# Four-block transformer with adaptive norms, mixed attention branches and gated feed-forwards

A Trainium2 kernel in Tile, and a series of changes to it. Each change is traced through the code, then its result is given.

The kernel keeps eight feature-major tiles `x` of 128 by 256 in SBUF and passes them through feed-forward, mixer and cross-attention phases. Weights stream in over `nc.sync`, are split into high and low float32r parts by ScalarE and VectorE, and meet the activations in three TensorE products per block that accumulate in PSUM banks. Inside the phases other than `ffn`, `weave` steps a main generator and its branch threads in turn, so Python decides the order in which instructions are written; Tile derives semaphores and slot waits from the tile accesses. The modulation rows `mod[layer][i]` are built column by column by `ada_tile` on VectorE and completed by `ada_finish`. In the first two layers `between` paces that work inside `ffn`, and `spread` paces it inside `mixer`.

## The inputs

The reference program's inputs, by name, type and shape:

~~~text
x: float32 [1, 256, 1024]
c: float32 [1, 1024]
positions: int32 [1, 256]
ada_w: float32 [2, 1024, 9216]
ada_b: float32 [2, 9216]
ffn1_norm: float32 [2, 1024]
ffn1_w_in: float32 [2, 1024, 5632]
ffn1_w_out: float32 [2, 2816, 1024]
mix_norm: float32 [2, 1024]
mix_w_in: float32 [2, 1024, 3088]
q_norm: float32 [2, 64]
k_norm: float32 [2, 64]
conv_w: float32 [2, 31, 256]
conv_b: float32 [2, 256]
conv_norm_g: float32 [2, 256]
conv_norm_b: float32 [2, 256]
gla_gate_w: float32 [2, 16, 256]
gla_gate_b: float32 [2, 256]
gla_out_norm: float32 [2, 64]
mix_w_out: float32 [2, 1024, 1024]
ffn2_norm: float32 [2, 1024]
ffn2_w_in: float32 [2, 1024, 5632]
ffn2_w_out: float32 [2, 2816, 1024]
mem_2: float32 [1, 256, 1024]
positions_2: int32 [1, 256]
norm_mix_2: float32 [2, 1024]
norm_x_2: float32 [2, 1024]
norm_mem_2: float32 [2, 1024]
x_wq_2: float32 [2, 1024, 512]
x_wkv_2: float32 [2, 1024, 1024]
x_q_norm_2: float32 [2, 128]
x_k_norm_2: float32 [2, 128]
x_wo_2: float32 [2, 512, 1024]
norm_ffn_2: float32 [2, 1024]
ffn_w_in_2: float32 [2, 1024, 5632]
ffn_w_out_2: float32 [2, 2816, 1024]
ev_w_in_2: float32 [1, 1024, 3080]
ev_conv_qkv_2: float32 [1, 4, 1536]
ev_a_log_2: float32 [1, 4]
ev_dt_bias_2: float32 [1, 4]
ev_o_norm_2: float32 [1, 128]
ev_conv_b_w_2: float32 [1, 4, 512]
ev_conv_b_b_2: float32 [1, 512]
ev_gate_a_w_2: float32 [1, 8, 64, 64]
ev_gate_a_b_2: float32 [1, 512]
ev_gate_x_w_2: float32 [1, 8, 64, 64]
ev_gate_x_b_2: float32 [1, 512]
ev_lru_l_2: float32 [1, 512]
ev_w_out_2: float32 [1, 1024, 1024]
od_w_in_2: float32 [1, 1024, 1952]
od_c_q_norm_2: float32 [1, 64]
od_c_k_norm_2: float32 [1, 64]
od_lam_q1_2: float32 [1, 64]
od_lam_k1_2: float32 [1, 64]
od_lam_q2_2: float32 [1, 64]
od_lam_k2_2: float32 [1, 64]
od_c_sub_norm_2: float32 [1, 128]
od_q_lat_norm_2: float32 [1, 256]
od_w_uq_2: float32 [1, 256, 384]
od_kv_lat_norm_2: float32 [1, 128]
od_w_ukv_2: float32 [1, 128, 768]
od_d_q_norm_2: float32 [1, 96]
od_d_k_norm_2: float32 [1, 96]
od_w_out_2: float32 [1, 1024, 1024]
~~~

## The kernel

This version passes the check below. Parts that the changes do not touch are left out, as marked.

~~~python
import math
from collections import defaultdict
from contextlib import ExitStack, contextmanager
import numpy as np
import concourse.bass as bass
import concourse.tile as tile
from concourse import mybir
F32 = mybir.dt.float32
F32R = mybir.dt.float32r
BF16 = mybir.dt.bfloat16
I32 = mybir.dt.int32
AF = mybir.ActivationFunctionType
ALU = mybir.AluOpType
AX = mybir.AxisListType
PSUM = bass.MemoryType.PSUM
P = 128
S = 256
D = 1024
NK = D // P
FF = 2816
NF = FF // P
PIECE = 8
PPT = 1
EPS = 1e-6
NEG = -1e30
EXPS, SILUS, GELUS = 6, 18, 11
TABLE_SETS = {AF.Exp: EXPS, AF.Ln: EXPS, AF.Silu: SILUS, AF.Tanh: SILUS, AF.Sin: SILUS, AF.Gelu_apprx_tanh: GELUS}
N_TILES = 550
GRAIN = 3
BANKS = {"pj": 4, "sc": 2, "ms": 2}
def _ceil(a, b):
    return -(-a // b)
def _fm(a):
    return a.reshape(-1, P).T
def _two(a):
    return np.tile(a, 2).reshape(P, 1)
def _rows(a):
    return np.tile(a.reshape(1, -1), (P, 1))
def _taps(a):
    t, c = a.shape
    return a.T.reshape(c // P, P, t).transpose(1, 0, 2).reshape(P, -1)
def _col96(a):
    out = np.zeros((P, 1), a.dtype)
    out[:96, 0] = a
    return out
COLS = (
# ... lines 47 to 63 left out
COL_AT = {}
# ... lines 65 to 68 left out
N_COLS = _at
# ... lines 70 to 116 left out
CONSTS = _constants()
def _pack_block(inp, desc, out):
    if desc is None:
        return
    name, layer, row, pieces = desc
    w = inp[name][layer]
    for to, frm, width in pieces:
        out[:, to : to + width] = w[row : row + P, frm : frm + width]
class Thread:
    def __init__(self, gen):
        self.gen, self.done, self.value = gen, False, None
    def step(self):
        try:
            next(self.gen)
        except StopIteration as e:
            self.done, self.value = True, e.value
        return self.done
class Kernel:
    def __init__(self, ctx, tc, aps):
# ... lines 136 to 140 left out
        pool = lambda name, bufs, **kw: ctx.enter_context(tc.tile_pool(name=name, bufs=bufs, **kw))
# ... lines 142 to 155 left out
    def t(self, pool, shape, dtype, tag, bufs=None):
        self.uid += 1
        kw = {} if bufs is None else {"bufs": bufs}
        return pool.tile(shape, dtype, tag=tag, name=f"{tag}_{self.uid}", **kw)
    def w(self, tag, shape=(P, S), dtype=F32, bufs=None):
        if bufs is None:
            bufs = 2
            if tuple(shape) == (P, S) and dtype == F32:
                tag, bufs = "s", self.shorts
        return self.t(self.ph, list(shape), dtype, tag, bufs)
    def spare(self, i):
        return self.t(self.hm, [P, S], F32, f"m{'hl'[i // 8]}{i % 8}")
    def bank(self, tag="ms"):
        self.live[tag] += 1
        return self.t(self.pps, [P, 512], F32, tag, BANKS[tag])
    def free(self, n=1, tag="pj"):
        self.live[tag] -= n
    def room(self, n=1, tag="pj"):
        for _ in range(200):
            if self.live[tag] + n <= BANKS[tag]:
                break
            yield
    @contextmanager
    def phase(self, name, shorts=14):
        old = self.ph
        self.live = dict.fromkeys(BANKS, 0)
        self.shorts = shorts
        with self.tc.tile_pool(name=name, bufs=1, reuse_waits="tile") as p:
            self.ph = p
            yield
        self.ph = old
    def col(self, name, i=0, n=None):
        at, width = COL_AT[name]
        return self.cols[:, at + i : at + (width if n is None else i + n)]
    def const(self, name):
        return self.cst[name]
    def load_consts(self, group, pool, dtype=None):
        values, at = CONSTS[group]
        c = self.t(pool, list(values.shape), F32, "c_" + group, 1)
        self.nc.sync.dma_start(c, self.aps["consts_" + group])
        if dtype is not None:
            b = self.t(self.cp, list(values.shape), dtype, "b_" + group)
            self.nc.vector.tensor_copy(b, c)
            c = b
        return {k: c[:, a : a + n] for k, (a, n) in at.items()}
    def order_after(self, ins, names):
        dep = mybir.DependencyInfo(mybir.DependencyClass.NoSync, mybir.DependencyReason.DATA)
        for n in names:
            self.tc.add_manual_dep(ins, n, dep, reason="table set")
    def tables(self, which):
        if which == self.table_set:
            return
        nc = self.nc
        load = mybir.InstLoadActFuncSet(name=nc.get_next_instruction_name(), act_func_set_id=which, ins=[], outs=[])
        nc.scalar.add_instruction(load)
        self.order_after(load, self.table_users or ([self.table_load] if self.table_load else []))
        self.table_set, self.table_load, self.table_users = which, load.name, []
    def act(self, out, in_, func, **kw):
        assert TABLE_SETS[func] == self.table_set, (func, self.table_set)
        ins = self.nc.scalar.activation(out, in_, func, **kw).ins
        self.order_after(ins, [self.table_load])
        self.table_users.append(ins.name)
    def hold(self, which):
        while self.table_set != which or self.switching:
            yield
        self.holds += 1
    def release(self):
        self.holds -= 1
    def switch(self, which):
        self.switching = True
        while self.holds:
            yield
        self.switching = False
        self.tables(which)
    def setup(self):
        nc, cp = self.nc, self.cp
        self.cols = self.t(cp, [P, N_COLS], F32, "cols")
        nc.sync.dma_start(self.cols, self.aps["cols"])
        self.eps = self.t(cp, [P, 1], F32, "eps")
        nc.vector.memset(self.eps, EPS)
        self.ones = self.t(cp, [P, P], F32, "ones")
        nc.vector.memset(self.ones, 1.0)
    def load_fm(self, name, pool, tag, bufs=None):
        out = []
        for k in range(NK):
            x = self.t(pool, [P, S], F32, f"{tag}{k}", bufs)
            self.nc.sync.dma_start(x, self.aps[name][k * P : (k + 1) * P])
            out.append(x)
        return out
    def _piece(self):
        nc = self.nc
        q = self.npiece % PPT
        if q == 0:
            assert self.npiece // PPT < N_TILES
            self.raw = self.t(self.rawp, [P, PPT, PIECE * P], F32, "raw")
            nc.sync.dma_start(self.raw, self.aps["wstream"][self.npiece // PPT].rearrange("p (a b) -> p a b", a=PPT))
        wh = self.t(self.wp, [P, PIECE * P], F32R, "wh")
        wl = self.t(self.wp, [P, PIECE * P], F32R, "wl")
        src = self.raw[:, q, :]
        a = nc.scalar.activation(wh, src, AF.Copy).ins
        b = nc.vector.tensor_tensor(wl, src, wh, op=ALU.subtract).ins
        if self.pins:
            self.order_after(a, self.pins[:1])
            self.order_after(b, self.pins[1:])
        self.npiece += 1
        self.ready.append((wh, wl))
    def block(self, name, layer, row, col, n=1):
        if self.nblk % PIECE + n > PIECE:
            pad = PIECE - self.nblk % PIECE
            self.order += [None] * pad
            self.nblk += pad
        i = self.nblk
        while self.npiece * PIECE < min(i + n + 2 * PIECE, N_TILES * PPT * PIECE):
            self._piece()
        for j in range(n):
            self.order.append((name, layer, row, ((0, col + j * P, P),) if isinstance(col, int) else col))
        self.nblk += n
        wh, wl = self.ready[i // PIECE]
        o = (i % PIECE) * P
        return wh[:, o : o + n * P], wl[:, o : o + n * P]
    def mm(self, out, lhsT, rhs, start=True, stop=True):
        self.nc.tensor.matmul(out, lhsT, rhs, start=start, stop=stop, skip_group_check=True)
    def mm3(self, out, a, b, start, stop):
        self.mm(out, a[0], b[0], start, False)
        self.mm(out, a[0], b[1], False, False) if a[0].shape[1] == P else self.mm(out, a[1], b[0], False, False)
        self.mm(out, a[1], b[0], False, stop) if a[0].shape[1] == P else self.mm(out, a[0], b[1], False, stop)
    def split(self, src, tag, bufs=2, pool=None):
        hi = self.t(pool or self.ph, [P, S], F32R, tag + "h", bufs)
        lo = self.t(pool or self.ph, [P, S], F32R, tag + "l", bufs)
        self.nc.scalar.activation(hi, src, AF.Copy)
        self.mark = self.nc.vector.tensor_tensor(lo, src, hi, op=ALU.subtract).ins.name
        return hi, lo
    def split_h(self, src, k):
        hi = self.t(self.xs, [P, S], F32R, f"xh{k}")
        lo = self.t(self.xs, [P, S], F32R, f"xl{k}")
        self.nc.scalar.activation(hi, src, AF.Copy)
        self.nc.vector.tensor_tensor(lo, src, hi, op=ALU.subtract)
        return hi, lo
    def weave(self, main, *others):
        self.threads = [Thread(g) for g in others]
        self.others = list(self.threads)
        m = Thread(main)
        while not m.done or self.threads:
            if not m.done:
                m.step()
            for t in list(self.threads):
                if t.step():
                    self.threads.remove(t)
        return m.value
    def start(self, gen):
        t = Thread(gen)
        self.threads.append(t)
        return t
    def join(self, *threads):
        while not all(t.done for t in threads):
            yield
    def g_proj(self, h, name, layer, col, nk=NK, tag="pj"):
        if tag == "pj":
            yield from self.room()
        ps = self.bank(tag)[:, :S]
        for k in range(nk):
            self.mm3(ps, self.block(name, layer, k * P, col), h[k], k == 0, k == nk - 1)
            if k % GRAIN == GRAIN - 1:
                yield
        return ps
    def proj(self, *args, **kw):
        return self.whole(self.g_proj(*args, **kw))
    def whole(self, g):
        while True:
            try:
                next(g)
            except StopIteration as e:
                return e.value
    def g_proj_tok(self, h, name, layer, col, n, nk=NK):
        yield from self.room(2)
        ps = [self.bank("pj")[:, : n * P] for _ in range(2)]
        for k in range(nk):
            wh, wl = self.block(name, layer, k * P, col, n)
            for t in range(2):
                xh, xl = (a[:, t * P : (t + 1) * P] for a in h[k])
                self.mm(ps[t], xh, wh, k == 0, False)
                self.mm(ps[t], xh, wl, False, False)
                self.mm(ps[t], xl, wh, False, k == nk - 1)
                if n == 4 or t:
                    yield
        return ps
    def square(self, x, k):
        nc = self.nc
        sq = self.t(self.np, [P, S], F32, "sq", 3)
        nc.scalar.activation(sq, x, AF.Square)
        if 0 < k < NK - 2:
            s = self.t(self.np, [P, S], F32, "sqa", 2)
            nc.vector.tensor_tensor(s, self.sqs.pop(), sq, op=ALU.add)
            sq = s
        self.sqs.append(sq)
    def stats(self, out=None, units=0):
        nc = self.nc
        ps = self.bank()[:, :S]
        for n, sq in enumerate(self.sqs):
            self.mm(ps, self.ones, sq, n == 0, n == 2)
        self.sqs = []
        for _ in range(units):
            next(self.filler, None)
        self.rs = self.t(self.np, [P, S], F32, "rs", 1) if out is None else out
        self.act(self.rs, ps, AF.Ln, bias=self.eps, scale=1.0 / D)
        self.act(self.rs, self.rs, AF.Exp, scale=-0.5)
        self.pins = (self.table_users[-1],)
# ... lines 363 to 390 left out
    def g_rstd(self, srcs, ones, scale, parts=slice(0, P)):
# ... lines 392 to 400 left out
        for n, sq in enumerate(sqs):
            self.mm(ss[parts], ones, sq[parts], n == 0, n == len(sqs) - 1)
        yield
        r = self.w("rs")
# ... lines 405 to 431 left out
            out.append(o)
        self.free(free)
        return out
    def g_rms(self, ps, ones, scale, gain, parts=slice(0, P), free=0):
        r = yield from self.g_rstd([(ps, parts)], ones, scale, parts)
        out = self.w("rms")
        self.nc.vector.scalar_tensor_tensor(out[parts], ps, gain, r[parts], op0=ALU.mult, op1=ALU.mult)
        self.free(free)
        return out
    def residual(self, ps, x, f, gate):
        y = x[f]
        if gate is None:
            self.nc.vector.tensor_tensor(y, ps, x[f], op=ALU.add)
        else:
            self.nc.vector.scalar_tensor_tensor(y, ps, gate[:, f : f + 1], x[f], op0=ALU.mult, op1=ALU.add)
        if not self.last:
            self.square(y, f)
        return y
    def accumulators(self):
        b = [self.bank("pj") for _ in range(4)]
        return [b[f % 4][:, (f // 4) * S : (f // 4 + 1) * S] for f in range(NK)]
    def g_out(self, o, order, name, layer, x, gate=None, units=0):
        get = lambda k: o[k].value if isinstance(o[k], Thread) else o[k]
        early, late = order[:-1], order[-1]
        acc, todo, fresh = [None] * 4, [[] for _ in range(4)], set(range(4))
        def add(b):
            if acc[b] is None:
                acc[b] = self.bank("pj")
            for k in todo[b]:
                for half in range(2):
                    self.mm3(acc[b][:, half * S : (half + 1) * S], self.block(name, layer, k * P, (b + 4 * half) * P), get(k),
                             b in fresh, False)
                    fresh.discard(b)
            todo[b] = []
        for k in early:
            if isinstance(o[k], Thread):
                yield from self.join(o[k])
            for b in range(4):
                todo[b].append(k)
                if acc[b] is not None or self.live["pj"] < BANKS["pj"]:
                    add(b)
                    yield
        for b in range(4):
            if acc[b] is None:
                yield from self.room()
                add(b)
        if isinstance(o[late], Thread):
            yield from self.join(o[late], *self.others)
        for half in range(2):
            for b in range(4):
                f = b + 4 * half
                out = acc[b][:, half * S : (half + 1) * S]
                self.mm3(out, self.block(name, layer, late * P, f * P), get(late), False, True)
                self.residual(out, x, f, gate)
        self.stats(units=units)
        return x
    def ffn(self, x, wi, wo, layer, gain, shift=None, gate=None, between=None, units=0, last=False):
        nc = self.nc
        with self.phase(f"ffn{self.uid}"):
            acc, hs = None, []
            for j in range(NF):
                if j == 0:
                    h, (pa, pb) = self.whole(self.g_first(x, gain, shift, [(wi, layer, 0), (wi, layer, FF)]))
                    self.tables(SILUS)
                else:
                    pa = self.proj(h, wi, layer, j * P, tag="sc")
                    pb = self.proj(h, wi, layer, FF + j * P, tag="ms")
                sa = self.w("sa")
                self.act(sa, pa, AF.Silu)
                m = self.w("m")
                nc.vector.tensor_tensor(m, pb, sa, op=ALU.mult)
                hs.append(self.split(m, "hs", 4))
                if between is not None:
                    between(j)
                if acc is None:
                    self.live["pj"] = 0
                    acc = self.accumulators()
                if 0 < j:
                    for f in range(NK):
                        self.mm3(acc[f], self.block(wo, layer, (j - 1) * P, f * P), hs[j - 1], j == 1 and f < 4, False)
            self.tables(EXPS)
            self.last = last
            for f in range(NK):
                self.mm3(acc[f], self.block(wo, layer, (NF - 1) * P, f * P), hs[-1], False, True)
                self.residual(acc[f], x, f, gate)
            if not last:
                self.stats(units=units)
        return x
    def ada_tile(self, layer, t):
        nc = self.nc
        raw = self.t(self.adaraw, [P, D], F32, "adaraw", self.ada_bufs)
        nc.sync.dma_start(raw, self.aps["adastream"][layer * 72 + t])
        ins = nc.vector.scalar_tensor_tensor(raw, raw, 1.0, self.cact, op0=ALU.mult, op1=ALU.mult,
                                             accum_out=self.mod[layer][t // 8][:, t % 8 : t % 8 + 1]).ins
        if self.mark:
            self.order_after(ins, [self.mark])
    def ada_finish(self, layer, i):
        nc = self.nc
        m = self.mod[layer][i]
        at = COL_AT[f"ada_b{layer}"][0] + 8 * i
        nc.vector.tensor_tensor(m, m, self.cols[:, at : at + 8], op=ALU.add)
        norm = ("ffn1_norm", "mix_norm", "ffn2_norm")[i // 3]
        if i % 3 == 1:
            nc.vector.scalar_tensor_tensor(m, m, 1.0, self.col(f"{norm}{layer}"), op0=ALU.add, op1=ALU.mult)
        elif i % 3 == 2 and i != 5:
            nc.vector.tensor_scalar(m, m, 0.5, None, op0=ALU.mult)
        return m
    def make_ada(self, rows):
        for layer, i in rows:
            self.mod[layer][i] = self.t(self.adap, [P, 8], F32, f"mod{layer}_{i}")
            for t in range(8 * i, 8 * i + 8):
                self.ada_tile(layer, t)
                if t % 8 == 7:
                    self.ada_finish(layer, i)
                yield
    def g_rope_tables(self, name, inv, pool):
# ... lines 548 to 563 left out
        for c in (c1, c2, c3):
            nc.vector.scalar_tensor_tensor(a, n, -c, a, op0=ALU.mult, op1=ALU.add)
        nc.vector.tensor_scalar(a, a, math.pi, -math.pi, op0=ALU.min, op1=ALU.max)
        yield
        sin, cos = (self.t(pool, [P, S], F32, n) for n in ("sin", "cos"))
# ... lines 569 to 591 left out
    def g_softmax(self, heads, scale, mask, bias=None):
# ... lines 593 to 604 left out
        for sc in scs:
# ... lines 606 to 610 left out
            for t, (a, b) in enumerate(spans):
                nc.vector.tensor_reduce(mx[:, t : t + 1], src[:, a:b], axis=AX.X, op=ALU.max, negate=True)
            nc.vector.tensor_scalar(mx, mx, scale, None, op0=ALU.mult)
            out.append((src, mx))
        yield
        res = []
        for src, mx in out:
            e = self.w("e", (P, width), bufs=self.n_e)
            sm = self.w("sm", (P, 2), bufs=6)
            for t, (a, b) in enumerate(spans):
                self.act(e[:, a:b], src[:, a:b], AF.Exp, bias=mx[:, t : t + 1], scale=scale,
                                     accum_out=sm[:, t : t + 1])
            res.append((e, sm))
        yield
        for e, sm in res:
            nc.vector.reciprocal(sm, sm)
        return res, spans
    def g_weigh(self, ps, spans, vs, po, parts=(slice(0, P),)):
        nc = self.nc
        width = spans[1][1]
        full = width == 512
        order = [(0, 0), (1, 0), (1, 1)] if not full else [(0, 0), (1, 0), (0, 1), (1, 1)]
        ptss = []
        for p in ps:
            pt = self.bank()
            for i, (t, m) in enumerate(order):
                src = p[:, spans[t][0] + m * P : spans[t][0] + (m + 1) * P]
                nc.tensor.transpose(pt[:, i * P : (i + 1) * P], src, self.const("ident"))
            pts = self.w("pts", (P, width), bufs=3)
            nc.scalar.activation(pts, pt[:, :width], AF.Copy)
            ptss.append(pts)
            yield
        po.append(self.bank()[:, :S])
        outs = [po[0][a] for a in parts]
        for v, pts, out in zip(vs, ptss, outs):
            self.mm(out, v[0], pts[:, :S], True, False)
        for v, pts, out in zip(vs, ptss, outs):
            if full:
                self.mm(out, v[1], pts[:, S:512], False, True)
            else:
                self.mm(out[:, P:S], v[1], pts[:, S : S + P], False, True)
        yield
    def g_attend(self, heads, vs, scale, mask, po, parts=(slice(0, P),)):
        res, spans = yield from self.g_softmax(heads, scale, mask)
        for e, sm in res:
            for t, (a, b) in enumerate(spans):
                self.nc.vector.tensor_scalar(e[:, a:b], e[:, a:b], sm[:, t : t + 1], None, op0=ALU.mult)
        yield
        yield from self.g_weigh([e for e, _ in res], spans, vs, po, parts)
    def mixer(self, x, l, rows=()):
        def spread(gen, every):
            for _ in gen:
                for _ in range(every):
                    yield
        with self.phase(f"mix{l}", 20):
            self.n_e = 4
            return self.weave(self.g_mixer(x, l), spread(self.make_ada(rows), 32 // max(1, len(rows))))
    def g_mixer(self, x, l):
        nc = self.nc
        W = "mix_w_in"
        o = [None] * 8
        pad, sr = [], []
        cols = [(W, l, c + i * P) for i in range(2) for c in (1792, 1536)]
        h, ps = yield from self.g_first(x, self.mod[l][4], self.mod[l][3], cols)
        self.tables(SILUS)
        for i in range(2):
            g, a = ps[2 * i], ps[2 * i + 1]
            s = self.w("sg")
            self.act(s, g, AF.Tanh, scale=0.5)
            p = self.w("pad", (P, 30 + S))
            nc.gpsimd.memset(p[:, :30], 0.0)
            nc.vector.scalar_tensor_tensor(p[:, 30:], s, 1.0, a, op0=ALU.add, op1=ALU.mult)
            self.free(2)
            pad.append(p)
        for i in range(2):
            r = yield from self.g_proj(h, W, l, 2816 + i * P)
            s = self.w("sr", bufs=2)
            self.act(s, r, AF.Silu)
            self.free()
            sr.append(s)
        self.tables(EXPS)
        conv = self.start(self.g_conv(pad, l))
        ps = self.bank("pj")
        for k in range(NK):
            c = slice((l * NK + k) * 16, (l * NK + k + 1) * 16)
            self.mm3(ps[:16, :S], (self.smallh[:, c], self.smalll[:, c]), h[k], k == 0, k == NK - 1)
        cg = self.w("cg", bufs=1)
        nc.vector.tensor_copy(cg[:16], ps[:16, :S])
        self.free()
        gates = [self.start(self.g_gla_gate(cg, l, i)) for i in range(2)]
        pv = yield from self.g_proj_tok(h, W, l, 2560, 2)
        vt = []
        for t in range(2):
            v = self.w("cv", bufs=2)
            nc.scalar.activation(v, pv[t], AF.Copy)
            self.free()
            vt.append(v)
        for i in range(2):
            cq = yield from self.g_proj(h, W, l, 2048 + i * P)
            ck = yield from self.g_proj(h, W, l, 2304 + i * P)
            o[6 + i] = self.start(self.g_gla(cq, ck, vt, gates[i], sr[i], l, i))
        pv = yield from self.g_proj_tok(h, W, l, 1024, 4)
        va = []
        for t in range(2):
            v = self.w("va", (P, 512))
            nc.scalar.activation(v, pv[t], AF.Copy)
            self.free()
            va.append(v)
        for i in range(4):
            q = yield from self.g_proj(h, W, l, i * P)
            k = yield from self.g_proj(h, W, l, 512 + i * P)
            o[i] = self.start(self.g_pair(q, k, va, l, i))
        yield from self.join(conv)
        o[4], o[5] = conv.value
        return (yield from self.g_out(o, [6, 7, 4, 5, 0, 1, 2, 3], "mix_w_out", l, x, LazyGate(self, l, 5), units=self.units[l, 1]))
    def g_conv(self, pad, l):
        nc = self.nc
        taps = self.w("taps", (P, 62), bufs=1)
        nc.vector.tensor_scalar(taps, self.col(f"conv_w{l}"), 0.5, None, op0=ALU.mult)
        ns = []
        for i in range(2):
            tap = lambda j: taps[:, 31 * i + j : 31 * i + j + 1]
            y = self.w("cy")
            nc.vector.tensor_scalar(y, pad[i][:, :S], tap(0), self.col(f"conv_b{l}", i, 1), op0=ALU.mult, op1=ALU.add)
            for j in range(1, 31):
                nc.vector.scalar_tensor_tensor(y, pad[i][:, j : j + S], tap(j), y, op0=ALU.mult, op1=ALU.add)
                if j % 3 == 2:
                    yield
            pm = self.bank()[:, :S]
            self.mm(pm, self.const("b64"), y)
            yield
            nc.vector.tensor_tensor(y, y, pm, op=ALU.subtract)
            ns.append((yield from self.g_rms(y, self.const("b64"), 1.0, self.col(f"conv_norm_g{l}", i, 1))))
        out = []
        self.tables(SILUS)
        for i in range(2):
            s = self.w("cs")
            self.act(s, ns[i], AF.Silu, bias=self.col(f"conv_norm_b{l}", i, 1))
            ns[i] = s
        self.tables(EXPS)
        for i in range(2):
            out.append(self.split(ns[i], "ob"))
        yield
        return out
    def g_gla_gate(self, cg, l, i):
        nc = self.nc
        pz = self.bank()[:, :S]
        self.mm(pz, self.gatew[:, l * S + i * P : l * S + (i + 1) * P], cg[:16])
        yield
        gb = self.col(f"gla_gate_b{l}", i, 1)
        z = self.w("gz")
        nc.scalar.activation(z, pz, AF.Abs, bias=gb)
        mn = self.w("gmn")
        nc.vector.tensor_scalar(mn, pz, gb, 0.0, op0=ALU.add, op1=ALU.min)
        self.act(z, z, AF.Exp, scale=-1.0)
        self.act(z, z, AF.Ln, bias=1.0)
        yield
        nc.vector.tensor_tensor(mn, mn, z, op=ALU.subtract)
        G = self.w("gG")
        nc.vector.tensor_tensor_scan(G, self.const("scan"), mn, 0.0, op0=ALU.mult, op1=ALU.add)
        yield
        eG, emG, dG = self.w("geG"), self.w("gemG"), self.w("gdG")
# ... lines 773 to 780 left out
    def g_gla(self, cq, ck, vt, gate, sr, l, i):
        nc = self.nc
        ident = self.const("ident")
        yield from self.join(gate)
        eG, emG, dG = gate.value
        qt, kt, ke = self.w("gqt"), self.w("gkt"), self.w("gke")
# ... lines 787 to 798 left out
        for hh in range(2):
# ... lines 800 to 804 left out
            A = self.w("gA")
# ... lines 806 to 836 left out
    def g_pair(self, pq, pk, va, l, i):
        b64 = self.const("b64")
        q, k = yield from self.g_rms2([pq, pk], [self.col(f"q_norm{l}"), self.col(f"k_norm{l}")], b64, 1.0, 2)
        q, k = yield from self.g_rope([q, k], *self.rope1, self.const("half"))
        r = [slice(64 * n, 64 * n + 64) for n in range(2)]
        po = []
        vs = [[va[t][:, i * P + 64 * n : i * P + 64 * n + 64] for t in range(2)] for n in range(2)]
        yield from self.g_attend([(q[a], k[a]) for a in r], vs, 0.125, self.bf["causal"], po, r)
        return self.split(po[0], "oa", 4)
# ... lines 846 to 863 left out
    def g_memory(self, l):
        self.mem = []
        for k in range(NK):
            m = self.w("memt", bufs=2)
            self.nc.sync.dma_start(m, self.aps["memT"][k * P : (k + 1) * P])
            yield
            self.mem.append(self.normed(m, k, self.col(f"norm_mem{l}"), None, self.rmem, self.hm, "m"))
            yield
    def g_filler(self):
        nc = self.nc
        W = "x_wkv_2"
# ... lines 875 to 900 left out
    def g_keys(self, l):
        for kk in self.keys:
            r = yield from self.g_rstd([(kk, slice(0, P))], self.ones, 1.0 / P)
            self.nc.vector.scalar_tensor_tensor(kk, kk, self.col(f"x_k_norm{l}"), r, op0=ALU.mult, op1=ALU.mult)
            yield
    def cross(self, x, l):
        with self.phase(f"cross{l}", 16):
            self.n_e = 3
            return self.weave(self.g_cross(x, l))
    def g_cross(self, x, l):
        ks, vs = self.keys, self.values
        if l == 0:
            self.start(self.g_memory(1))
        def head(ps, i):
            q = yield from self.g_rms(ps, self.ones, 1.0 / P, self.col(f"x_q_norm{l}"), free=1)
            po = []
            yield from self.g_attend([(q, ks[i])], [[v[:, i * P : (i + 1) * P] for v in vs]], P**-0.5, None, po)
            return self.split(po[0], "xo", 4)
        h, ps = yield from self.g_first(x, self.col(f"norm_x{l}"), None, [("x_wq_2", l, i * P) for i in range(4)])
        o = [self.start(head(p, i)) for i, p in enumerate(ps)]
        return (yield from self.g_out(o, [0, 1, 2, 3], "x_wo_2", l, x, units=self.units[2 + l, 1]))
    def g_conv4(self, ps, taps, bias, y):
        nc = self.nc
# ... lines 924 to 936 left out
    def softplus(self, out, z, shape):
        nc = self.nc
        a, u, v = self.w("spa", shape), self.w("spu", shape), self.w("spv", shape)
        nc.scalar.activation(a, z, AF.Abs)
        self.act(a, a, AF.Exp, scale=-1.0)
        nc.vector.tensor_scalar(u, a, 1.0, None, op0=ALU.add)
        self.act(v, u, AF.Ln)
        nc.vector.tensor_scalar(u, u, -1.0, None, op0=ALU.add)
        nc.vector.tensor_tensor(a, a, u, op=ALU.subtract)
        nc.vector.tensor_tensor(v, v, a, op=ALU.add)
        nc.vector.scalar_tensor_tensor(out, z, 0.0, v, op0=ALU.max, op1=ALU.add)
    def even(self, x):
        with self.phase("even", 18):
            return self.weave(self.g_even(x))
    def g_even(self, x):
        nc = self.nc
        W = "ev_w_in_2"
# ... lines 954 to 971 left out
        def short(ps, n, i):
            y = yield from self.g_conv4(ps, self.col("ev_conv_qkv", 4 * (n + i), 4), None, self.w("c4a", bufs=8))
            yield from self.hold(SILUS)
            self.act(y, y, AF.Silu)
            self.release()
            return y
        def operands(i, first=None):
            out = []
            for j, n in enumerate((0, 4, 8)):
                ps = first[j] if first else (yield from self.g_proj(h, W, 0, (n + i) * P))
                out.append(self.start(short(ps, n, i)))
            return out
        def z(i):
            ps = yield from self.g_proj(h, W, 0, 1536 + i * P)
            sz = self.spare(i)
            self.act(sz, ps, AF.Silu)
            self.free()
            return sz
        def pair(ops, i):
            yield from self.switch(SILUS)
            szs = []
            for n in range(2):
                szs.append((yield from z(i + n)))
            for n in range(2):
                yield from self.join(*ops[n])
            return [[t.value for t in ops[n]] + [szs[n]] for n in range(2)]
        def deltas(ops, i):
            yield from self.room()
            po = {"bank": self.bank("pj"), "fresh": True, "left": 2}
            for n in range(2):
                o[i + n] = self.start(self.g_delta(ops[n], gates, i + n, po))
        a = yield from operands(0, first)
        b = yield from operands(1)
        yield from self.join(gates)
        ops = yield from pair([a, b], 0)
        yield from self.switch(EXPS)
# ... lines 1008 to 1022 left out
        yield from self.switch(SILUS)
        yield from self.join(*xb)
        yield from self.switch(GELUS)
        for i in range(4):
# ... lines 1027 to 1033 left out
        for i in range(4):
            o[4 + i] = self.start(self.g_lru(xb[i].value, gel[i], lc, i))
        return (yield from self.g_out(o, [4, 5, 6, 7, 0, 1, 2, 3], "ev_w_out_2", 0, x, units=self.units[2, 0]))
    def g_gates(self, pb):
        nc = self.nc
# ... lines 1039 to 1117 left out
    def g_lru(self, gates, gel, lc, i):
# ... lines 1119 to 1124 left out
        nc.vector.scalar_tensor_tensor(a2, a2, 1.0, th, op0=ALU.add, op1=ALU.mult)
        nc.vector.tensor_scalar(a2, a2, -0.25, 2.0**-62, op0=ALU.mult, op1=ALU.max)
        yield
        self.act(a2, a2, AF.Ln)
# ... lines 1129 to 1136 left out
    def g_delta(self, ops, gates, i, pair):
# ... lines 1138 to 1166 left out
        NT = self.w("NT", (P, 2, 64))
# ... lines 1168 to 1259 left out
    def odd(self, x):
        with self.phase("odd", 20):
            self.n_e = 6
            return self.weave(self.g_odd(x))
    def g_odd(self, x):
        nc = self.nc
        W = "od_w_in_2"
# ... lines 1267 to 1273 left out
        def kv_latent():
            kv = yield from self.g_rms(pkv, self.ones, 1.0 / P, self.col("od_kv_lat_norm"), free=1)
            return self.split(kv, "kv")
# ... lines 1277 to 1312 left out
        for t in range(2):
# ... lines 1314 to 1316 left out
            vc.append(a)
        yield from self.join(kv, ql, krot)
        kv, ql, krot = kv.value, ql.value, krot.value[0]
        yield from self.room(2)
# ... lines 1321 to 1336 left out
        for i in range(4):
# ... lines 1338 to 1347 left out
            o[i] = self.start(self.g_diff(q, k, vc, dist, lm, sub, i))
        return (yield from self.g_out(o, [4, 5, 6, 0, 1, 2, 7, 3], "od_w_out_2", 0, x, units=self.units[3, 0]))
    def g_q_latent(self, pq):
        r = yield from self.g_rstd([(p, slice(0, P)) for p in pq], self.ones, 1.0 / 256)
        out = []
        for i in range(2):
            a = self.w("qlat")
            self.nc.vector.scalar_tensor_tensor(a, pq[i], self.col("od_q_lat_norm", i, 1), r, op0=ALU.mult, op1=ALU.mult)
            out.append(self.split(a, "ql"))
            self.free()
        yield
        return out
# ... lines 1360 to 1405 left out
    def g_prepare(self):
        nc = self.nc
        yield from self.g_mem_stats()
        yield from self.g_memory(0)
        self.cst = self.load_consts("both", self.cp)
        self.cst.update(self.load_consts("first", self.adap))
        self.bf = self.load_consts("masks", self.ph, BF16)
        yield
        raw = self.w("smallraw", (P, 320), bufs=1)
        nc.sync.dma_start(raw, self.aps["smallw"])
        self.smallh = self.t(self.cp, [P, 320], F32R, "smallh")
        self.smalll = self.t(self.cp, [P, 320], F32R, "smalll")
        nc.scalar.activation(self.smallh, raw, AF.Copy)
        nc.vector.tensor_tensor(self.smalll, raw, self.smallh, op=ALU.subtract)
        self.gatew = self.t(self.adap, [16, 2 * S], F32, "gatew")
        nc.sync.dma_start(self.gatew, self.aps["gatew"])
        yield
        self.rope1 = yield from self.g_rope_tables("positions", self.const("inv"), self.adap)
    def g_prepare2(self):
        self.rope2 = yield from self.g_rope_tables("positions_2", self.const("inv2"), self.late)
    def run(self, stop=None):
        nc = self.nc
        self.setup()
        self.mod = [[None] * 9, [None] * 9]
        ada_ctx = ExitStack()
        self.adap = ada_ctx.enter_context(self.tc.tile_pool(name="ada", bufs=1))
        self.cact = self.t(self.adap, [P, D], F32, "cact")
        nc.sync.dma_start(self.cact, self.aps["c"].partition_broadcast(P))
        self.tables(SILUS)
        self.act(self.cact, self.cact, AF.Silu)
        self.units = defaultdict(int, {(0, 0): 2, (0, 1): 2, (0, 2): 1, (1, 0): 1, (2, 1): 3, (2, 2): 2, (3, 0): 1})
        self.filler = self.g_filler()
        x = self.load_fm("xT", self.xp, "x")
        with self.tc.tile_pool(name="ada0", bufs=1) as self.adaraw:
            self.ada_bufs = 8
            for _ in self.make_ada([(0, 0), (0, 1)]):
                pass
        self.adaraw, self.ada_bufs = self.adap, 2
        self.tables(EXPS)
        for k in range(NK):
            self.square(x[k], k)
        self.stats()
        def between(gens):
            left = [0.0] * len(gens)
            def go(j):
                for n, (gen, per) in enumerate(gens):
                    left[n] += per / (NF - 1)
                    while left[n] >= 1.0 - 1e-6 or j == NF - 1:
                        left[n] -= 1.0
                        if next(gen, self) is self:
                            break
            return go
        done = lambda name: name == stop
        for l in range(2):
            m = self.mod[l]
            rows = {0: ([(0, i) for i in (2, 3, 4, 6, 7)], [(0, 5)], [(0, 8), (1, 0), (1, 1), (1, 2)]),
                    1: ([(1, i) for i in range(3, 8)], [], [(1, 8)])}[l]
            gens = [[(self.make_ada(r), 8 * len(r))] for r in (rows[0], rows[2])]
            if l == 0:
                gens[0].append((self.g_prepare(), 38))
            x = self.ffn(x, "ffn1_w_in", "ffn1_w_out", l, m[1], m[0], LazyGate(self, l, 2), between(gens[0]), self.units[l, 0],
                         done(f"f1_{l}"))
            if done(f"f1_{l}"):
                break
            x = self.mixer(x, l, rows[1])
            if done(f"mx_{l}"):
                break
            x = self.ffn(x, "ffn2_w_in", "ffn2_w_out", l, m[7], m[6], LazyGate(self, l, 8), between(gens[1]), self.units[l, 2],
                         done(f"f2_{l}"))
            if done(f"f2_{l}"):
                break
        else:
            ada_ctx.close()
            self.late = self.ctx.enter_context(self.tc.tile_pool(name="late", bufs=1))
            self.cst.update(self.load_consts("second", self.late))
            ada_ctx = ExitStack()
            for l in range(2):
                x = self.even(x) if l == 0 else self.odd(x)
                if done(f"m2_{l}"):
                    break
                x = self.cross(x, l)
                if done(f"xa_{l}"):
                    break
                last = l == 1 or done(f"f3_{l}")
                x = self.ffn(x, "ffn_w_in_2", "ffn_w_out_2", l, self.col(f"norm_ffn{l}"), units=self.units[2 + l, 2], last=last,
                             between=None if l else between([(self.g_prepare2(), 5)]))
                if last:
                    break
        for k in range(NK):
            nc.sync.dma_start(self.aps["out_0_dram"][k * P : (k + 1) * P], x[k])
        ada_ctx.close()
class LazyGate:
    def __init__(self, kernel, layer, i):
        self.k, self.layer, self.i = kernel, layer, i
    def __getitem__(self, key):
        return self.k.mod[self.layer][self.i][key]
def build(stop=None):
    import concourse.bacc as bacc
    nc = bacc.Bacc("TRN2", target_bir_lowering=False, num_devices=1)
    shapes = {
        "wstream": ((N_TILES, P, PPT * PIECE * P), F32),
        "adastream": ((144, P, D), F32),
        "cols": ((P, N_COLS), F32),
        "c": ((D,), F32),
        "xT": ((D, S), F32),
        "memT": ((D, S), F32),
        "positions": ((S,), I32),
        "positions_2": ((S,), I32),
        "smallw": ((P, 320), F32),
        "gatew": ((16, 2 * S), F32),
        "lruw": ((P, 8 * P), F32),
    }
    shapes.update({"consts_" + g: (v.shape, F32) for g, (v, _) in CONSTS.items()})
    aps = {n: nc.dram_tensor(n, s, dt, kind="ExternalInput").ap() for n, (s, dt) in shapes.items()}
    aps["out_0_dram"] = nc.dram_tensor("out_0_dram", (D, S), F32, kind="ExternalOutput").ap()
# ... lines 1521 to 1552 left out
def kernel(**inputs):
    from concourse.bass_utils import run_bass_kernel_spmd
    nc, order = build()
    r = run_bass_kernel_spmd(nc, [arrays(inputs, order)], core_ids=[0])
    out = np.asarray(r.results[0]["out_0_dram"])
    return np.ascontiguousarray(out.T)[None]
~~~

## The check

Each version is built for the chip and then run in the instruction-level simulator with its race detector on. The run must end, and the outputs must be finite and agree with the reference within bounds. A version can fail by a data race (a PSUM bank conflict among them), a semaphore race, a deadlock, NaN or inf, wrong values, a read of memory that it has not written, or a refusal by the build. The simulator fills memory that was never written with NaN and refuses most reads of bytes that still belong to an earlier tile. Tile gives a tile its slot at its first write; tiles of one tag take their slots in the order in which the code first writes them, while other ready work may be reordered; a deadlock over slots is found when the kernel is built.

## Change 1, to the kernel above

~~~diff
--- before.py
+++ after.py
@@ -1458,9 +1458,9 @@
         done = lambda name: name == stop
         for l in range(2):
             m = self.mod[l]
-            rows = {0: ([(0, i) for i in (2, 3, 4, 6, 7)], [(0, 5)], [(0, 8), (1, 0), (1, 1), (1, 2)]),
-                    1: ([(1, i) for i in range(3, 8)], [], [(1, 8)])}[l]
-            gens = [[(self.make_ada(r), 8 * len(r))] for r in (rows[0], rows[2])]
+            rows = {0: ([(0, i) for i in range(2, 8)], [(0, 8), (1, 0), (1, 1), (1, 2)]),
+                    1: ([(1, i) for i in range(3, 8)], [(1, 8)])}[l]
+            gens = [[(self.make_ada(r), 8 * len(r))] for r in rows]
             if l == 0:
                 gens[0].append((self.g_prepare(), 38))
             x = self.ffn(x, "ffn1_w_in", "ffn1_w_out", l, m[1], m[0], LazyGate(self, l, 2), between(gens[0]), self.units[l, 0],
~~~

The change puts row (0, 5) into the first `ffn`, makes `rows` two lists per layer, and leaves the `mixer` call passing `rows[1]`. Two things are to be checked: whether a `mod` row requested by both `mixer` and `gens[1]` gets its slot and right values at each use, and whether `mod[l][5]` is finished before the mixer's `residual` reads it.

For layer 0 `rows[1]` holds four rows, so `mixer` weaves 32 tiles at `32 // 4` = 8 steps, and `gens[1]` then builds the same rows again. Each request calls `self.t` on `self.adap`, whose `bufs=1` gives one slot per tag such as `mod0_8`. The first tile is touched only by its eight `accum_out` writes and `ada_finish`, all earlier in the code than the second tile's first write, so its release waits for nothing later. Outside `ada_finish`, nothing reads row (0, 8) until `LazyGate(self, l, 8)` looks it up in the second `ffn`'s residuals. Rows (1, 0) to (1, 2) are looked up in layer 1. Every lookup finds the second, complete tile. Row (1, 8) repeats the pattern in layer 1.

Row (l, 5) lies in `range(2, 8)` and in `range(3, 8)`, both served by `gens[0]`. At `j == NF - 1`, which is 21, `go` calls `next` until the generator ends, and `ada_finish` is written in the same step as tile 7. The first `ffn` returns after that, so the mixer's `residual` follows every write in code and Tile orders the read.

Verdict: it passes the check.

Result: the version passed the check.

## Change 2, to the kernel above

~~~diff
--- before.py
+++ after.py
@@ -476,7 +476,7 @@
                 yield from self.room()
                 add(b)
         if isinstance(o[late], Thread):
-            yield from self.join(o[late], *self.others)
+            yield from self.join(o[late])
         for half in range(2):
             for b in range(4):
                 f = b + 4 * half
~~~

The change makes `g_out` join only `o[late]` before the last products and residuals, no longer the threads in `self.others`. Two things are to be checked: whether the woven `make_ada` thread has emitted every `ada_tile` and `ada_finish` of `mod[0][5]` before `residual` reads it through `LazyGate`, and whether any woven thread left at that point finishes before the phase pool closes.

`spread(self.make_ada(rows), 32 // max(1, len(rows)))` has one row here, so `ada_tile` for column t is written in thread step 32t + 1: column 4 in step 129, column 7 with `ada_finish` in step 225. `weave` gives the main generator and this thread one step each per round. The printed yields of `g_mixer` before the residuals are 4 + 8 + 8 + 16 + 16 = 52, and `g_out` adds at most 7 × 4 = 28. The body of `g_first` is left out; one yield for each of the 32 weight blocks handed to it would make 112. `room` and the remaining joins add rounds while they wait for banks and branches, but they never wait for `make_ada`, and column 7 would need 113 such rounds.

So main reaches `residual(out, x, f, gate)` with the last columns of `mod[0][5]` not yet written in code. Tile sees a read with no earlier writer and orders the later write after it. The read of `gate[:, f : f + 1]` meets unwritten memory. Earlier columns also lack the `ada_b0` bias, but that fault shows only when outputs are compared.

The leftover thread does finish: `weave` loops while `self.threads` is not empty, inside the phase. That comes too late for `residual`.

Verdict: it reads memory that it has not written, or goes out of bounds.

Result: the version read memory that it had not written, or went out of bounds.

~~~text
RuntimeError: Attempt to read data for sbuf tensor mod0_5_561_2908 (id: 509) accessed memory that's uninitialized
~~~

## Change 3, to the kernel above

~~~diff
--- before.py
+++ after.py
@@ -1458,7 +1458,7 @@
         done = lambda name: name == stop
         for l in range(2):
             m = self.mod[l]
-            rows = {0: ([(0, i) for i in (2, 3, 4, 6, 7)], [(0, 5)], [(0, 8), (1, 0), (1, 1), (1, 2)]),
+            rows = {0: ([(0, i) for i in (2, 3, 4, 6)], [(0, 5), (0, 7)], [(0, 8), (1, 0), (1, 1), (1, 2)]),
                     1: ([(1, i) for i in range(3, 8)], [], [(1, 8)])}[l]
             gens = [[(self.make_ada(r), 8 * len(r))] for r in (rows[0], rows[2])]
             if l == 0:
~~~

The change moves ada row (0, 7) from the first `ffn` to `mixer`, so that `spread` paces two rows there at 16 steps a tile. Two things are to be checked: whether `mod[0][5]` and `mod[0][7]` are both finished before their first readers, and whether the added `adaraw` loads and the order of their VectorE instructions after `self.mark` leave a schedule in which every slot is released.

With `[(0, 5), (0, 7)]` the budget is `32 // 2` = 16, so the thread writes column 7 and `ada_finish` of row 5 in step 113, those of row 7 in step 241, and ends in step 257. `Thread.done` becomes true only on `StopIteration`. `o[late]` is `o[3]`, a Thread from `self.start`, so `g_out` runs `yield from self.join(o[late], *self.others)` before any `residual`, and `weave` steps the ada thread in each round that main waits. Row 5 is therefore complete in code before `residual` reads it. Outside `ada_finish`, row 7 is first read through `m[7]`, looked up in the call of the second `ffn`, after `mixer` has returned.

The mixer's 16 loads share two `adaraw` slots, since `self.ada_bufs` is 2. Load k + 2 waits for the one VectorE instruction that uses load k. That instruction waits for its own load, for `self.cact`, and for the instruction named by `self.mark`, a `split` already written. Each of these waits points to earlier code, and no branch reads these `mod` rows before the join, so every slot is released.

Verdict: it passes the check.

Result: the version passed the check.

## Change 4, to the kernel above

~~~diff
--- before.py
+++ after.py
@@ -664,7 +664,7 @@
                     yield
         with self.phase(f"mix{l}", 20):
             self.n_e = 4
-            return self.weave(self.g_mixer(x, l), spread(self.make_ada(rows), 32 // max(1, len(rows))))
+            return self.weave(self.g_mixer(x, l), spread(self.make_ada(rows), 60 // max(1, len(rows))))
     def g_mixer(self, x, l):
         nc = self.nc
         W = "mix_w_in"
~~~

The change raises the `spread` budget in `mixer` from 32 to 60 steps, so the tiles of the woven ada row are emitted further apart. Two things are to be checked: whether the join on `self.others` in `g_out` still ends with `mod[0][5]` finished before `residual` reads it, and whether the later `ada_tile` instructions, ordered after `self.mark`, leave `adaraw` slots and queues free of a cycle.

Layer 0 weaves one row, so the budget is 60 steps a tile: column 7 and `ada_finish` of `mod[0][5]` come in step 421, and `StopIteration` in step 481. `g_out` stops at `yield from self.join(o[late], *self.others)`, and `self.others` holds that Thread object even after `weave` removes it from `self.threads`. While main yields in `join`, the loop `for t in list(self.threads)` keeps stepping the ada thread, which waits for nothing of main's. All eight columns and the bias add therefore precede the first `residual` in code, and Tile orders the read after them. In layer 1 `rows[1]` is empty, and the thread ends in its first step.

The tiles written during that wait take their `self.mark` from the latest `split`, an instruction written before them on the same VectorE queue. Each of the two `adaraw` slots is freed by one VectorE instruction, which needs its load, `self.cact` and that mark. The final products and their `block` calls come after the join in code, and no ada instruction depends on them. The waits point only backwards, so no cycle forms.

Verdict: it passes the check.

Result: the version passed the check.

## Change 5, on top of change 1

~~~diff
--- before.py
+++ after.py
@@ -291,9 +291,8 @@
         self.nc.scalar.activation(hi, src, AF.Copy)
         self.nc.vector.tensor_tensor(lo, src, hi, op=ALU.subtract)
         return hi, lo
-    def weave(self, main, *others):
-        self.threads = [Thread(g) for g in others]
-        self.others = list(self.threads)
+    def weave(self, main):
+        self.threads = []
         m = Thread(main)
         while not m.done or self.threads:
             if not m.done:
@@ -476,7 +475,7 @@
                 yield from self.room()
                 add(b)
         if isinstance(o[late], Thread):
-            yield from self.join(o[late], *self.others)
+            yield from self.join(o[late])
         for half in range(2):
             for b in range(4):
                 f = b + 4 * half
@@ -657,14 +656,10 @@
                 self.nc.vector.tensor_scalar(e[:, a:b], e[:, a:b], sm[:, t : t + 1], None, op0=ALU.mult)
         yield
         yield from self.g_weigh([e for e, _ in res], spans, vs, po, parts)
-    def mixer(self, x, l, rows=()):
-        def spread(gen, every):
-            for _ in gen:
-                for _ in range(every):
-                    yield
+    def mixer(self, x, l):
         with self.phase(f"mix{l}", 20):
             self.n_e = 4
-            return self.weave(self.g_mixer(x, l), spread(self.make_ada(rows), 32 // max(1, len(rows))))
+            return self.weave(self.g_mixer(x, l))
     def g_mixer(self, x, l):
         nc = self.nc
         W = "mix_w_in"
@@ -722,7 +717,7 @@
             o[i] = self.start(self.g_pair(q, k, va, l, i))
         yield from self.join(conv)
         o[4], o[5] = conv.value
-        return (yield from self.g_out(o, [6, 7, 4, 5, 0, 1, 2, 3], "mix_w_out", l, x, LazyGate(self, l, 5), units=self.units[l, 1]))
+        return (yield from self.g_out(o, [6, 7, 4, 5, 0, 1, 2, 3], "mix_w_out", l, x, self.mod[l][5], units=self.units[l, 1]))
     def g_conv(self, pad, l):
         nc = self.nc
         taps = self.w("taps", (P, 62), bufs=1)
@@ -1467,7 +1462,7 @@
                          done(f"f1_{l}"))
             if done(f"f1_{l}"):
                 break
-            x = self.mixer(x, l, rows[1])
+            x = self.mixer(x, l)
             if done(f"mx_{l}"):
                 break
             x = self.ffn(x, "ffn2_w_in", "ffn2_w_out", l, m[7], m[6], LazyGate(self, l, 8), between(gens[1]), self.units[l, 2],
~~~

The change removes the woven ada thread from `mixer` and `weave`, drops the join on `self.others`, and passes `self.mod[l][5]` to `g_out` directly. Two things are to be checked: whether `mod[l][5]` is a finished tile in both layers when `g_mixer` reaches `g_out`, and whether `gens[1]` alone finishes each remaining `mod` row before its first reader.

In the version it starts from, `rows[0]` already contains row 5 in both layers: `range(2, 8)` for layer 0 and `range(3, 8)` for layer 1. The `go` that `between(gens[0])` returns is called in each of the first `ffn`'s 22 trips, and at `j == NF - 1` its `while` repeats until `next(gen, self)` returns `self`. `make_ada` writes `ada_finish` in the same step as tile 7. The argument `self.mod[l][5]` is evaluated when `g_mixer` reaches its `return`, after that `ffn`, so it is a tile with all eight columns written and the bias added. `residual` slices it as `gate[:, f : f + 1]`, and no join is needed.

`gens[1]` of layer 0 builds (0, 8), (1, 0), (1, 1) and (1, 2), and is exhausted in trip 21. The residuals that look up row 8 follow that loop. `m[1]`, `m[0]` and `LazyGate(self, l, 2)` of layer 1 are looked up in layer 1. `gens[1]` of layer 1 builds (1, 8) before its own residuals in the same way. Each row is built once, and its first reader outside `ada_finish` stands later in the code.

Verdict: it passes the check.

Result: the version passed the check.

## Change 6, on top of change 3

~~~diff
--- before.py
+++ after.py
@@ -1458,7 +1458,7 @@
         done = lambda name: name == stop
         for l in range(2):
             m = self.mod[l]
-            rows = {0: ([(0, i) for i in (2, 3, 4, 6)], [(0, 5), (0, 7)], [(0, 8), (1, 0), (1, 1), (1, 2)]),
+            rows = {0: ([(0, i) for i in (2, 3, 4)], [(0, 5), (0, 6), (0, 7)], [(0, 8), (1, 0), (1, 1), (1, 2)]),
                     1: ([(1, i) for i in range(3, 8)], [], [(1, 8)])}[l]
             gens = [[(self.make_ada(r), 8 * len(r))] for r in (rows[0], rows[2])]
             if l == 0:
~~~

The change moves ada row (0, 6) from the first `ffn` into `mixer`, so that `spread` now paces three rows at 10 steps a tile. Two things are to be checked: whether the join on `self.others` leaves all three `mod` rows finished before `residual` and the second `ffn` read them, and whether the 24 `adaraw` loads, whose VectorE instructions are ordered after `self.mark`, can take their two slots without a deadlock.

Three rows give `32 // 3` = 10 steps a tile. Rows 5, 6 and 7 receive their last column and `ada_finish` in thread steps 71, 151 and 231, and the generator ends in step 241. `self.others` holds this Thread, and `g_out` joins it together with `o[3]` before the loop that calls `residual`; `done` is set only after `StopIteration`. So all 24 tiles and three `ada_finish` calls stand before the first residual in code. `m[7]` and `m[6]` are looked up from the list `m` when the second `ffn` is called, after `mixer` returns, and Tile orders their readers after those writes.

The 24 loads take the tag `adaraw` with two slots, in code order. Load k + 2 needs the VectorE instruction of load k, the only one that uses that tile. Besides its load and `self.cact`, that instruction needs the `split` named in `self.mark`, written earlier on VectorE. The three `mod` tags are each requested once, so their single slots are free. Each wait leads to earlier code, and the chain ends without a deadlock.

Verdict: it passes the check.

Result: the version passed the check.
